# A change to a kernel

A Trainium2 kernel in raw Bass. Each change is traced through the code before it is run; then its result is given, and at the end why.

## The inputs

From the reference program:

~~~python
D_MODEL = 1024
BATCH = 1
SEQ = 256
DEPTH = 2
CHUNK = 64
N_BRANCH = 4
W_BRANCH = 512
LRU_HEADS = 8
LRU_BLOCK = W_BRANCH // LRU_HEADS
LRU_CONV = 4
LRU_C = 8.0
SWA_HEADS = 8
SWA_KV_HEADS = 2
SWA_HEAD_DIM = W_BRANCH // SWA_HEADS
SWA_WINDOW = 128
SWA_PREV_CHUNKS = SWA_WINDOW // CHUNK - 1
ROPE_THETA = 10000.0
MLSTM_HEADS = 4
MLSTM_HEAD_DIM = W_BRANCH // MLSTM_HEADS
CONV_WIDTH = 31
D_FF = 2816
FFN_RESIDUAL = 0.5
PLE_DIM = 256
N_NORMS = 4
LN_EPS = 1e-5
DEEPNORM_ALPHA = (2 * DEPTH) ** 0.25
DEEPNORM_BETA = (8 * DEPTH) ** -0.25
MASK_VALUE = -1e30
_COLS = (W_BRANCH, W_BRANCH,
         SWA_HEADS * SWA_HEAD_DIM, SWA_KV_HEADS * SWA_HEAD_DIM, SWA_KV_HEADS * SWA_HEAD_DIM,
         W_BRANCH, W_BRANCH, W_BRANCH, W_BRANCH, MLSTM_HEADS, MLSTM_HEADS,
         W_BRANCH, W_BRANCH,
         N_BRANCH * D_MODEL)
SPLIT_POINTS = tuple(int(c) for c in np.cumsum(_COLS)[:-1])
N_IN = int(sum(_COLS))
MLSTM_F_COL = SPLIT_POINTS[9]
~~~

The reference program's inputs, by name, type and shape:

~~~text
x: float32 [1, 256, 1024]
p: float32 [2, 1, 256, 256]
ln_g: float32 [2, 4, 1024]
ln_b: float32 [2, 4, 1024]
ffn_w_in: float32 [2, 2, 1024, 5632]
ffn_w_out: float32 [2, 2, 2816, 1024]
w_in: float32 [2, 1024, 8968]
b_in: float32 [2, 8968]
conv_w: float32 [2, 4, 512]
conv_b: float32 [2, 512]
w_rg: float32 [2, 2, 8, 64, 64]
b_rg: float32 [2, 2, 512]
lru_lambda: float32 [2, 512]
sinks: float32 [2, 8]
dw_w: float32 [2, 31, 512]
dw_b: float32 [2, 512]
cln_g: float32 [2, 512]
cln_b: float32 [2, 512]
w_br: float32 [2, 4, 512, 1024]
w_out: float32 [2, 1024, 1024]
ple_w: float32 [2, 256, 1024]
ple_gate_w: float32 [2, 1024, 1024]
ple_gate_b: float32 [2, 1024]
~~~

## The kernel

This version passes the check below. Parts that the changes do not touch are left out, as marked.

~~~python
from contextlib import ExitStack
import numpy as np
import concourse.bass as bass
from concourse import mybir
F32 = mybir.dt.float32
F32R = mybir.dt.float32r
ALU = mybir.AluOpType
ACT = mybir.ActivationFunctionType
AX_X = mybir.AxisListType.X
P = 128
DEPTH = 2
T = 256
TT = T // P
D = 1024
KD = D // P
DFF = 2816
NFF = DFF // 256
W = 512
KW = W // P
NB = 4
L = 64
NCH = T // L
PAD = L
TAPS = 31
LTAPS = 4
HEADS_C = 4
ALPHA = float((2 * DEPTH) ** 0.25)
EPS = 1e-5
MASKED = -1e30
RING = 3
SLOT = 2048
A_X, A_Y, B_Q, B_K, B_V = 0, 512, 1024, 1536, 1664
C_Q, C_K, C_V, C_O, C_I, C_F = 1792, 2304, 2816, 3328, 3840, 3844
D_A, D_G, GATES = 3848, 4360, 4872
N_IN = 8968
GROUPS = [D_G, D_A, A_X, A_Y, C_Q, C_K, C_V, C_O, B_Q, "kv"]
ORDER = [0, 2, 1, 3]
STEP_SLOT = (0, 1, 0, 1)
CONV_OPS = TAPS * KW
BY_TOKENS = [(0, 0), (0, 1), (1, 0), (1, 1)]
BY_COLUMNS = [(0, 0), (1, 0), (0, 1), (1, 1)]
FFN_CHUNKS = 3 * NFF
AT_FFN1 = 0
AT_IN = AT_FFN1 + FFN_CHUNKS
AT_STEP = AT_IN + 2 * len(GROUPS)
AT_OUT = AT_STEP + 3 * 2 * NB
AT_FFN2 = AT_OUT + 4
AT_PW = AT_FFN2 + FFN_CHUNKS
AT_PG = AT_PW + 1
CHUNKS = AT_PG + 4
PC_IN = 0
PC_K2 = 70
PC_CW, PC_CB, PC_RG, PC_LAM = 72, 88, 92, 100
PC_DB, PC_CG, PC_CLB = 104, 108, 112
ROWS0 = 116
PC_DW = 116
PC_G = PC_DW + TAPS * KW
PC_B = PC_G + 32
PCN = PC_B + 32
K_ID, K_TRI, K_ROT, K_COS, K_SIN, K_SEL, K_ONE = 0, 128, 256, 384, 640, 896, 1408
K_N = K_ONE + 256
def bias_col(off):
    return PC_IN + (off // P if off < C_I else 30 + (off - D_A) // P)
# ... lines 64 to 81 left out
def build(nc, x, p, ln_g, ln_b, ffn_w_in, ffn_w_out, w_in, b_in, conv_w, conv_b, w_rg, b_rg,
# ... lines 83 to 85 left out
    with ctx:
        def sb(name, shape, dt=F32):
            return ctx.enter_context(nc.sbuf_tensor(name, shape, dt))
        def sem(name):
            return ctx.enter_context(nc.semaphore(name))
        raw = sb("raw", [P, RING, SLOT])
        whi = sb("whi", [P, RING, SLOT], F32R)
        wlo = sb("wlo", [P, RING, SLOT], F32R)
        xtok = sb("xtok", [P, TT, D])
# ... lines 95 to 100 left out
        xhi = sb("xhi", [P, KD, PAD + T], F32R)
# ... lines 102 to 106 left out
        S = sb("S", [P, 8, 1024])
        kc = sb("kc", [P, K_N])
# ... lines 109 to 128 left out
        ones_d = sb("ones_d", [P, P])
# ... lines 130 to 134 left out
        def s4(i):
            return S[:, i, :].rearrange("p (m t) -> p m t", m=KW)
# ... lines 137 to 144 left out
        PT = S[:, 4:6, :].rearrange("p a (h j) -> p a h j", h=8)
# ... lines 146 to 149 left out
        ps = ctx.enter_context(nc.psum_tensor("ps", [P, 8, 512], F32))
        ident = kc[:, K_ID:K_ID + P]
        raw_full = [sem(f"raw_full{i}") for i in range(RING)]
# ... lines 153 to 167 left out
        chunk_used = sem("chunk_used")
# ... lines 169 to 171 left out
        ident_in = sem("ident_in")
# ... lines 173 to 220 left out
        pg_done = sem("pg_done")
# ... lines 222 to 242 left out
        var_made = sem("var_made")
        vec_step = sem("vec_step")
        vw_made = sem("vw_made")
        whi_made = sem("whi_made")
        wlo_made = sem("wlo_made")
        xT_made = sem("xT_made")
        x_in = sem("x_in")
        xhat_T = sem("xhat_T")
        xhat_made = sem("xhat_made")
        xhi_made = sem("xhi_made")
        xlo_made = sem("xlo_made")
        xtok_made = sem("xtok_made")
        z_made = sem("z_made")
        zs_made = sem("zs_made")
        phi = bhi[:, 0, 0:2, :]
        plo = blo[:, 0, 0:2, :]
        block = ctx.enter_context(nc.Block())
        @block.sync
        def _(sp):
            def chunk(c, src, shape, j=0):
                slot = c % RING
                if not (isinstance(j, int) and c < RING):
                    sp.wait_ge(wlo_made, RING * j + (c - RING + 1))
                n = int(np.prod(shape))
                dst = raw[:, slot, 0:n]
                if len(shape) == 2:
                    dst = dst.rearrange("p (k n) -> p k n", k=shape[0])
                elif len(shape) == 3:
                    dst = dst.rearrange("p (k u n) -> p k u n", k=shape[0], u=shape[1])
                for u in range(2):
                    a = (slice(None), slice(None), u) if len(shape) == 3 else \
                        (slice(None), slice(u * shape[0] // 2, (u + 1) * shape[0] // 2))
                    sp.dma_start(dst[a], src[a]).then_inc(raw_full[slot], 16)
            def tiles(w, k0, kn, c0, cn):
                return w.rearrange("(k p) n -> p k n", p=P)[:, k0:k0 + kn, c0:c0 + cn]
            def ffn(c0, l, f):
                win = ffn_w_in[l, f].rearrange("(k p) (u n) -> p k u n", p=P, u=2)
                wout = ffn_w_out[l, f].rearrange("(k p) n -> p k n", p=P)
                def gate_up(c, j, kk, jj=0):
                    chunk(c, win[:, 4 * kk:4 * kk + 4, :, bass.ts(j, 256)], (4, 2, 256), jj)
                gate_up(c0, 0, 0)
                gate_up(c0 + 1, 0, 1)
                gate_up(c0 + 2, 1, 0)
                gate_up(c0 + 3, 1, 1)
                chunk(c0 + 4, wout[:, 0:2, :], (2, 1024))
                with sp.Fori(1, NFF - 1) as j:
                    gate_up(c0 + 2, j + 1, 0, j)
                    gate_up(c0 + 3, j + 1, 1, j)
                    chunk(c0 + 4, wout[:, bass.ts(j, 2), :], (2, 1024), j)
                chunk(c0 + 32, wout[:, 2 * (NFF - 1):2 * NFF, :], (2, 1024))
            for t in range(TT):
                sp.dma_start(xtok[:, t, :], x[0, P * t:P * t + P, :]).then_inc(x_in, 16)
            sp.dma_start(kc[:, K_ID:K_ID + P], consts[:, K_ID:K_ID + P]).then_inc(ident_in, 16)
            for l in range(DEPTH):
                base = l * CHUNKS
                ffn(base + AT_FFN1, l, 0)
                for g, off in enumerate(GROUPS):
                    for kk in range(2):
                        c = base + AT_IN + 2 * g + kk
# ... lines 302 to 314 left out
                    for cg in range(2):
                        chunk(c, tiles(w_out[l], 4 * kk, 4, cg * W, W), (4, W))
                        c += 1
                ffn(base + AT_FFN2, l, 1)
                chunk(base + AT_PW, tiles(ple_w[l], 0, 2, 0, D), (2, D))
                c = base + AT_PG
                for kk in range(2):
                    for cg in range(2):
                        chunk(c, tiles(ple_gate_w[l], 4 * kk, 4, cg * W, W), (4, W))
                        c += 1
            sp.wait_ge(xtok_made, 8 * DEPTH - 1)
            sp.dma_start(out[0, 0:P, :], xtok[:, 0, :]).then_inc(out_done, 16)
            for h in range(2):
                sp.wait_ge(last_made, h + 1)
                sp.dma_start(out[0, P:T, W * h:W * h + W], xtok[:, 1, W * h:W * h + W]).then_inc(out_done, 16)
            sp.wait_ge(out_done, 48)
        @block.gpsimd
        def _(pool):
            step = [0]
            def link(ins):
                step[0] += 1
                ins.then_inc(pool_step, 1)
                pool.wait_ge(pool_step, step[0])
            def load_gb(l, i):
                for dst, src in ((g_bc, ln_g), (b_bc, ln_b)):
                    pool.dma_start(dst[:, :], src[l, i:i + 1, :].to_broadcast([P, D])).then_inc(gb_in, 16)
            def load_layer(l):
                for par in range(2):
                    a = 64 * par
                    pool.dma_start(
                        wbd[a:a + 64, :, a:a + 64],
                        w_rg[l].rearrange("g (m q) i j -> q i (g m) j", q=2)[par]).then_inc(lay_in, 16)
                pool.dma_start(wif[:, :, :], w_in[l].rearrange("(k p) n -> p k n", p=P)[:, :, C_I:C_I + 8]).then_inc(lay_in, 16)
                pool.dma_start(bif[:, :], b_in[l:l + 1, C_I:C_I + 8].rearrange("o (g h) -> (o h) g", g=2),
                               allow_slow_non_contiguous=True).then_inc(lay_in, 16)
                pool.dma_start(cvb[:, :], b_in[l:l + 1, C_V:C_V + W].to_broadcast([P, W])).then_inc(lay_in, 16)
                pool.dma_start(bvb[:, :], b_in[l:l + 1, B_V:B_V + P].to_broadcast([P, P])).then_inc(lay_in, 16)
                pool.dma_start(snk[:, :], sinks[l:l + 1, :].to_broadcast([P, 8])).then_inc(lay_in, 16)
            nc.gpsimd.memset(xhi[:, :, 0:PAD].bitcast(F32), 0.0)
            nc.gpsimd.memset(xlo[:, :, 0:PAD].bitcast(F32), 0.0)
            nc.gpsimd.memset(half[:, :], -0.5)
            nc.gpsimd.memset(ones_d[:, :], 1.0 / W)
            link(nc.gpsimd.memset(wbd[:, :, :], 0.0))
            for l in range(DEPTH):
                prow = S[:, 2 + 3 * l:5 + 3 * l, 0:P]
                def row(tile, a, n, src):
                    pool.dma_start(prow[a:a + n, tile, :], src.rearrange("(r c) -> r c", c=P)).then_inc(rows_in[l], 16)
                row(0, PC_IN, 30, b_in[l, 0:C_I])
                row(0, PC_IN + 30, 40, b_in[l, D_A:N_IN])
# ... lines 364 to 376 left out
                row(2, 32, 32, ln_b[l].rearrange("n c -> (n c)"))
            pool.dma_start(kc[:, K_ID + P:], consts[:, K_ID + P:]).then_inc(consts_in, 16)
            load_gb(0, 0)
            load_layer(0)
            for l in range(DEPTH):
                for i in range(4):
# ... lines 383 to 395 left out
                    for t in range(TT if nn < 4 * DEPTH - 1 else 1):
                        pool.wait_ge(xhat_made, 3 * nn + 2 * t + 1)
                        link(nc.gpsimd.tensor_tensor(xtok[:, t, :], r[:, t, :], g_bc[:, :], ALU.mult))
                        ins = nc.gpsimd.tensor_tensor(xtok[:, t, :], xtok[:, t, :], b_bc[:, :], ALU.add)
                        ins.then_inc(xtok_made, 1)
                    if nn < 4 * DEPTH - 1:
                        pool.wait_ge(xtok_made, 2 * (nn + 1))
                        if i == 0:
                            pool.wait_ge(sc_made, l + 1)
# ... lines 405 to 409 left out
        def _(act):
            made = [0]
            step = [0]
            def link(ins):
                step[0] += 1
                ins.then_inc(act_step, 1)
                act.wait_ge(act_step, step[0])
            def hi(c, j=0, kv=False):
                slot = c % RING
                act.wait_ge(raw_full[slot], 32 * (c // RING + 1) + 32 * j)
                if c >= RING:
                    act.wait_ge(chunk_used, c - RING + 1 + RING * j)
                if kv:
                    src = raw[:, slot, 0:1024].rearrange("p (k n) -> p k n", k=4)
                    dst = whi[:, slot, 0:1536].rearrange("p (k n) -> p k n", k=4)
                    for h in range(2):
                        for u in range(2):
                            nc.scalar.copy(dst[:, :, 128 * h + 64 * u:128 * h + 64 * u + 64],
                                           src[:, :, 64 * h:64 * h + 64])
                    nc.scalar.copy(dst[:, :, 256:384], src[:, :, 128:256]).then_inc(whi_made, 1)
                else:
                    nc.scalar.copy(whi[:, slot, :], raw[:, slot, :]).then_inc(whi_made, 1)
            def his(upto, kv=()):
                while made[0] < min(upto, DEPTH * CHUNKS):
                    hi(made[0], kv=made[0] in kv)
                    made[0] += 1
            def ffn(c0, n0, middle=None):
                def group(n, c, par, j=0):
                    act.wait_ge(gate0_done, n + 1)
                    nc.scalar.activation(sil[:, 0, :], ps[:, 0, 0:256], ACT.Silu).then_inc(silu_made, 1)
                    act.wait_ge(chunk_used, c + 1 + RING * j)
                    nc.scalar.activation(sil[:, 1, :], ps[:, 1, 0:256], ACT.Silu).then_inc(silu_made, 1)
                    act.wait_ge(h_made, 2 * n + 2)
                    nc.scalar.copy(hhi[:, par, :, :], hf[:, :, :]).then_inc(hhi_made, 1)
                his(c0 + 4)
                c = made[0]
                group(n0, c0 + 1, 0)
                if middle is not None:
                    middle()
                with act.Fori(0, (NFF - 1) // 2) as j:
                    for u in range(2):
                        hi(c + 3 * u, 2 * j)
                        hi(c + 3 * u + 1, 2 * j)
                        group(2 * j + (n0 + 1 + u), c0 + 3 + 3 * u, (1 + u) % 2, 2 * j)
                        hi(c + 3 * u + 2, 2 * j)
                made[0] += FFN_CHUNKS - 3
            def split_x(n, l=None, i=None):
                for b in range(4):
                    act.wait_ge(xhat_T, 4 * n + b + 1)
                    if l is None:
                        ins = nc.scalar.copy(xhi[:, 2 * b:2 * b + 2, PAD:PAD + T],
                                             ps[:, 2 + b, :].rearrange("p (k t) -> p k t", k=2))
                    else:
                        for k in (2 * b, 2 * b + 1):
                            g = PC_G + 8 * i + k
                            ins = nc.scalar.activation(xhi[:, k, PAD:PAD + T],
                                                       ps[:, 2 + b, 256 * (k % 2):256 * (k % 2) + 256], ACT.Identity,
                                                       scale=pc[:, l, g:g + 1], bias=pc[:, l, g + 32:g + 33])
                    ins.then_inc(xhi_made, 1)
            def evac(l, dst, func, col, bank, signal, tiles=KW):
                for m in range(tiles):
                    ins = nc.scalar.activation(dst[:, m, :], ps[:, bank + m // 2, 256 * (m % 2):256 * (m % 2) + 256],
                                               func, bias=pc[:, l, col + m:col + m + 1])
                ins.then_inc(signal, 1)
            def flat(bank, n):
                return ps[:, bank:bank + n, :].rearrange("p a b -> p (a b)")
            his(1)
            split_x(0)
            for l in range(DEPTH):
                base = l * CHUNKS
                kv = (base + AT_STEP - 2, base + AT_STEP - 1)
                ffn(base + AT_FFN1, 2 * l * NFF)
                his(base + AT_IN + 3)
                if l == 0:
# ... lines 484 to 488 left out
                def group(g):
                    his(base + AT_IN + 2 * g + 4, kv)
                    act.wait_ge(chunk_used, base + AT_IN + 2 * g + 2)
                    his(base + AT_IN + 2 * g + 5, kv)
                group(0)
# ... lines 494 to 533 left out
                for s in range(8):
# ... lines 535 to 564 left out
                    if s == 5:
# ... lines 566 to 572 left out
                        ins.then_inc(bD_made, 1)
                        act.wait_ge(chunk_used, base + AT_STEP + 12)
                        act.wait_ge(bD_made, l + 1)
                        nc.scalar.copy(bhi[:, 1, :, :], s4(1)).then_inc(bhi_made, 1)
                for h in range(2):
                    act.wait_ge(prod_made, 8 * l + 7 + h)
                    nc.scalar.copy(xhi[:, 4 * h:4 * h + 4, PAD:PAD + T], merged[:, 4 * h:4 * h + 4, :]).then_inc(mhi_made, 1)
                    his(base + AT_OUT + 2 + h)
                his(base + AT_FFN2 + 3)
                split_x(4 * l + 2, l, 1)
                def embed():
                    act.wait_ge(pT_made, l + 1)
                    nc.scalar.copy(phi, S[:, 3, 512:1024].rearrange("p (k t) -> p k t", k=2)).then_inc(phi_made, 1)
                ffn(base + AT_FFN2, (2 * l + 1) * NFF, embed)
                his(base + AT_PW + 3)
                split_x(4 * l + 3, l, 2)
                his(base + CHUNKS)
                for a, (t, c) in enumerate(BY_COLUMNS):
                    act.wait_ge(z_made, 4 * l + a + 1)
                    z = S[:, 5 + t, W * c:W * c + W]
                    nc.scalar.activation(z, z, ACT.Sigmoid).then_inc(zs_made, 1)
                    if a == 0:
                        his(base + CHUNKS + 1)
                    if a == 2:
                        his(base + CHUNKS + 2)
                if l + 1 < DEPTH:
                    his(base + CHUNKS + 3)
                    split_x(4 * l + 4, l, 3)
        @block.vector
        def _(dve):
            made = [0]
            step = [0]
            def link(ins):
                step[0] += 1
                ins.then_inc(vec_step, 1)
                dve.wait_ge(vec_step, step[0])
            def lo(c, j=0, kv=False):
                slot = c % RING
                dve.wait_ge(whi_made, c + 1 + RING * j)
                if kv:
                    src = raw[:, slot, 0:1024].rearrange("p (k n) -> p k n", k=4)
                    high = whi[:, slot, 0:1536].rearrange("p (k n) -> p k n", k=4)
                    dst = wlo[:, slot, 0:1536].rearrange("p (k n) -> p k n", k=4)
                    for a, b, w in [(0, 0, 64), (64, 0, 64), (128, 64, 64), (192, 64, 64), (256, 128, 128)]:
                        ins = nc.vector.tensor_tensor(dst[:, :, a:a + w], src[:, :, b:b + w],
                                                      high[:, :, a:a + w].bitcast(F32), ALU.subtract)
                    ins.then_inc(wlo_made, 1)
                else:
                    nc.vector.tensor_tensor(wlo[:, slot, :], raw[:, slot, :], whi[:, slot, :].bitcast(F32),
                                            ALU.subtract).then_inc(wlo_made, 1)
            def los(upto, kv=()):
                while made[0] < min(upto, DEPTH * CHUNKS):
                    lo(made[0], kv=made[0] in kv)
                    made[0] += 1
            def ffn(c0, n0, middle=None):
                def group(n, par):
                    if not (isinstance(n, int) and n == 0):
                        dve.wait_ge(hlo_made, n)
                    for q in range(2):
                        dve.wait_ge(silu_made, 2 * n + q + 1)
                        nc.vector.scalar_tensor_tensor(hf[:, q, :], sil[:, q, :], 0.5, ps[:, q, 256:512],
                                                       ALU.mult, ALU.mult).then_inc(h_made, 1)
                    dve.wait_ge(hhi_made, n + 1)
                    nc.vector.tensor_tensor(hlo[:, par, :, :], hf[:, :, :], hhi[:, par, :, :].bitcast(F32),
                                            ALU.subtract).then_inc(hlo_made, 1)
                los(c0 + 4)
                c = made[0]
                group(n0, 0)
                if middle is not None:
                    middle()
                with dve.Fori(0, (NFF - 1) // 2) as j:
                    for u in range(2):
                        lo(c + 3 * u, 2 * j)
                        lo(c + 3 * u + 1, 2 * j)
                        group(2 * j + (n0 + 1 + u), (1 + u) % 2)
                        lo(c + 3 * u + 2, 2 * j)
                made[0] += FFN_CHUNKS - 3
            def make_xT(n, l=None, i=None):
                def low(b):
                    nc.vector.tensor_tensor(xlo[:, 2 * b:2 * b + 2, PAD:PAD + T], xT[:, 2 * b:2 * b + 2, :],
                                            xhi[:, 2 * b:2 * b + 2, PAD:PAD + T].bitcast(F32),
                                            ALU.subtract).then_inc(xlo_made, 1)
                for b in range(4):
                    dve.wait_ge(xhi_made, 4 * n + b + 1)
                    if l is None:
                        ins = nc.vector.tensor_copy(wide[:, W * b:W * b + W], ps[:, 2 + b, :])
                    else:
                        for k in (2 * b, 2 * b + 1):
                            g = PC_G + 8 * i + k
                            ins = nc.vector.tensor_scalar(xT[:, k, :], ps[:, 2 + b, 256 * (k % 2):256 * (k % 2) + 256],
                                                          pc[:, l, g:g + 1], pc[:, l, g + 32:g + 33], ALU.mult, ALU.add)
                    ins.then_inc(xT_made, 1)
                    dve.wait_ge(xT_made, 4 * n + b + 1)
                    low(b)
            def half_of(a, t, c):
                return a[:, t, W * c:W * c + W]
            def norm(l, i, quarters, upto):
                nn = 4 * l + i
                if nn == 0:
                    dve.wait_ge(x_in, 32)
                else:
                    dve.wait_ge(xtok_made, 2 * nn)
                def normalise(t):
                    dve.wait_ge(rstd_made, 2 * nn + t + 1)
                    for c in range(1 + t):
                        part = r[:, t, :] if t == 0 else half_of(r, t, c)
                        nc.vector.tensor_scalar(part, part, mv[:, t, 0:1], rstd[:, t:t + 1],
                                                ALU.subtract, ALU.mult).then_inc(xhat_made, 1)
                for a, (t, c, make) in enumerate(quarters):
                    make()
                    ins = nc.vector.bn_stats(stats[:, t, c, :], half_of(r, t, c))
                    if c == 1:
                        link(ins)
                        nc.vector.bn_aggr(mv[:, t, :], stats[:, t, :, :].rearrange("p a b -> p (a b)")).then_inc(var_made, 1)
                    if a == 2:
                        normalise(0)
                normalise(1)
                los(upto)
                if nn < 4 * DEPTH - 1:
                    make_xT(nn + 1, l, i)
            def residual(t, c, acc):
                link(nc.vector.scalar_tensor_tensor(half_of(r, t, c), half_of(xtok, t, c), ALPHA, acc,
                                                    ALU.mult, ALU.add))
            def ffn_quarters(n, last_chunk):
                def make(a, t, c):
                    if a < 3:
                        dve.wait_ge(down_done, 3 * n + a + 1)
                    else:
                        dve.wait_ge(chunk_used, last_chunk + 1)
                    residual(t, c, ps[:, 4 + 2 * t + c, :])
                return [(t, c, lambda a=a, t=t, c=c: make(a, t, c)) for a, (t, c) in enumerate(BY_TOKENS)]
            def log1p(t, s, e, q, pl, between=None):
                link(nc.vector.tensor_scalar(s, e, 2.0, None, ALU.add))
                link(nc.vector.reciprocal(q, s))
                link(nc.vector.tensor_tensor(s, e, q, ALU.mult))
                link(nc.vector.tensor_tensor(q, s, s, ALU.mult))
                link(nc.vector.tensor_scalar(pl, q, 1.0 / 15, None, ALU.mult))
                if between is not None:
                    between()
                for k in (13, 11, 9, 7, 5, 3):
                    link(nc.vector.scalar_tensor_tensor(pl, pl, 1.0 / k, q, ALU.add, ALU.mult))
                link(nc.vector.scalar_tensor_tensor(t, pl, 1.0, s, ALU.add, ALU.mult))
# ... lines 715 to 728 left out
            def branch_low(slot, src, count):
                dve.wait_ge(bhi_made, count)
                nc.vector.tensor_tensor(blo[:, slot, :, :], src, bhi[:, slot, :, :].bitcast(F32),
                                        ALU.subtract).then_inc(blo_made, 1)
            def merged_low(l, h):
                dve.wait_ge(mhi_made, 2 * l + h + 1)
                nc.vector.tensor_tensor(xlo[:, 4 * h:4 * h + 4, PAD:PAD + T], merged[:, 4 * h:4 * h + 4, :],
                                        xhi[:, 4 * h:4 * h + 4, PAD:PAD + T].bitcast(F32),
                                        ALU.subtract).then_inc(mlo_made, 1)
                los(l * CHUNKS + AT_OUT + 2 + h)
            def parameters():
                for l in range(DEPTH):
                    dve.wait_ge(prow_T, l + 1)
                    nc.vector.tensor_copy(pc[:, l, 0:ROWS0], ps[:, 2 + l, 0:ROWS0])
                    nc.vector.tensor_copy(pc[:, l, ROWS0:PC_G], ps[:, 2 + l, P:P + TAPS * KW])
                    nc.vector.tensor_copy(pc[:, l, PC_G:PCN], ps[:, 2 + l, 2 * P:2 * P + 64]).then_inc(pc_made, 1)
            def decay_arguments():
                dve.wait_ge(pc_made, DEPTH)
                for l in range(DEPTH):
                    lam = pc[:, l, PC_LAM:PC_LAM + 4]
                    link(nc.vector.tensor_scalar(spt[:, 0, 4 * l:4 * l + 4], lam, -1.0, None, ALU.mult))
                    link(nc.vector.tensor_scalar(spt[:, 5, 4 * l:4 * l + 4], spt[:, 0, 4 * l:4 * l + 4], 0.0, None, ALU.max))
                    ins = nc.vector.tensor_tensor(spt[:, 0, 4 * l:4 * l + 4], spt[:, 0, 4 * l:4 * l + 4], lam, ALU.max)
                    if l + 1 < DEPTH:
                        link(ins)
                    else:
                        ins.then_inc(lam_abs, 1)
            def recurrence_rates():
                dve.wait_ge(lam_exp, 1)
                log1p(spt[:, 4, :], spt[:, 2, :], spt[:, 1, :], spt[:, 3, :], spt[:, 4, :])
                link(nc.vector.tensor_scalar(spt[:, 4, :], spt[:, 4, :], 2.0, None, ALU.mult))
                link(nc.vector.tensor_tensor(spt[:, 4, :], spt[:, 4, :], spt[:, 5, :], ALU.add))
                nc.vector.tensor_scalar(lam4[:, :, :].rearrange("p l m -> p (l m)"), spt[:, 4, :], -8.0, None,
                                        ALU.mult).then_inc(lam_made, 1)
            los(1)
            make_xT(0)
            for l in range(DEPTH):
                base = l * CHUNKS
                kv = (base + AT_STEP - 2, base + AT_STEP - 1)
                ffn(base + AT_FFN1, 2 * l * NFF)
                los(base + AT_IN + 1)
                if l == 0:
                    parameters()
# ... lines 772 to 774 left out
                def group(g):
                    los(base + AT_IN + 2 * g + 4, kv)
                    dve.wait_ge(chunk_used, base + AT_IN + 2 * g + 2)
                los(base + AT_IN + 3, kv)
                dve.wait_ge(if_done, l + 1)
# ... lines 780 to 977 left out
                def mixed(a, t, c):
                    if t == 0:
                        dve.wait_ge(mix_done, 2 * l + c + 1)
                    else:
                        dve.wait_ge(chunk_used, base + AT_FFN2 - 1 + c)
                    residual(t, c, ps[:, 4 + 2 * t + c, :])
                norm(l, 1, [(t, c, lambda a=a, t=t, c=c: mixed(a, t, c)) for a, (t, c) in enumerate(BY_COLUMNS)],
                     base + AT_FFN2 + 2)
                def embed():
                    pT = S[:, 3, 512:1024]
                    dve.wait_ge(p_turned, l + 1)
                    nc.vector.tensor_copy(pT, ps[:, 2, :]).then_inc(pT_made, 1)
                    dve.wait_ge(phi_made, l + 1)
                    nc.vector.tensor_tensor(plo, pT.rearrange("p (k t) -> p k t", k=2), phi.bitcast(F32),
                                            ALU.subtract).then_inc(plo_made, 1)
                ffn(base + AT_FFN2, (2 * l + 1) * NFF, embed)
                los(base + AT_PW + 1)
                norm(l, 2, ffn_quarters(2 * l + 1, base + AT_PW - 1), base + AT_PW + 2)
                los(base + CHUNKS)
                dve.wait_ge(pb_in, 16 * (l + 1))
                def gate(a):
                    t, c = BY_COLUMNS[a]
                    if t == 0:
                        dve.wait_ge(pg_done, 2 * l + c + 1)
                    else:
                        dve.wait_ge(chunk_used, base + CHUNKS - 1 + c)
                    nc.vector.tensor_tensor(S[:, 5 + t, W * c:W * c + W], ps[:, 2 + 2 * t + c, :],
                                            S[:, 4, W * c:W * c + W], ALU.add).then_inc(z_made, 1)
                def embedded(a, t, c):
                    if a == 0:
                        gate(0)
                    if a < 3:
                        gate(a + 1)
                    if a == 0:
                        los(base + CHUNKS + 1)
                    e = S[:, 5 + t, W * c:W * c + W]
                    dve.wait_ge(zs_made, 4 * l + a + 1)
                    link(nc.vector.tensor_tensor(e, e, ps[:, 6 * t + c, :], ALU.mult))
                    residual(t, c, e)
                norm(l, 3, [(t, c, lambda a=a, t=t, c=c: embedded(a, t, c)) for a, (t, c) in enumerate(BY_COLUMNS)],
                     base + CHUNKS + 2)
            dve.wait_ge(gb_in, 32 * 4 * DEPTH)
# ... lines 1020 to 1025 left out
        def _(pe):
            xh, xl = xhi[:, :, PAD:PAD + T], xlo[:, :, PAD:PAD + T]
            def mm3(dst, a_hi, a_lo, b_hi, b_lo, start, stop):
                nc.tensor.matmul(dst, a_hi, b_hi, start=start, stop=False, skip_group_check=True)
                nc.tensor.matmul(dst, a_hi, b_lo, start=False, stop=False, skip_group_check=True)
                return nc.tensor.matmul(dst, a_lo, b_hi, start=False, stop=stop, skip_group_check=True)
            def weights(c, k, n):
                slot = c % RING
                return [w[:, slot, 0:k * n].rearrange("p (k n) -> p k n", k=k) for w in (whi, wlo)]
            def chunk_ready(c, j=0):
                pe.wait_ge(wlo_made, c + 1 + RING * j)
            def x_ready(n, k):
                pe.wait_ge(xlo_made, 4 * n + k // 2 + 1)
            def x_high(n, k):
                pe.wait_ge(xhi_made, 4 * n + k // 2 + 1)
            def fresh_chunk(c, kk, n, cols, banks, first, last, signal=None):
                chunk_ready(c)
                for pair in range(2):
                    x_high(n, 4 * kk + 2 * pair)
                    for m in range(4):
                        for k in (2 * pair, 2 * pair + 1):
                            x = xh[:, 4 * kk + k, :]
                            nc.tensor.matmul(banks[m], cols(whi, k, m), x, start=first and k == 0 and m % 2 == 0,
                                             stop=False, skip_group_check=True)
                            nc.tensor.matmul(banks[m], cols(wlo, k, m), x, start=False, stop=False, skip_group_check=True)
                for m in range(4):
                    for k in range(4):
                        if m == 0 and k % 2 == 0:
                            x_ready(n, 4 * kk + k)
                        ins = nc.tensor.matmul(banks[m], cols(whi, k, m), xl[:, 4 * kk + k, :], start=False,
                                               stop=last and k == 3, skip_group_check=True)
                    if m == 1 and signal is not None:
                        ins.then_inc(signal, 1)
                ins.then_inc(chunk_used, 1)
            def cm_chunk(c, kk, bank, bh, bl, first=True, last=True, fresh=None):
                if fresh is not None:
                    slot = c % RING
# ... lines 1063 to 1075 left out
            def tm_chunk(c, kk, kn, bank, cgs, ah, al, first, last, signal=None):
                w, v = weights(c, kn, W * len(cgs))
                for t in range(TT):
                    for i, cg in enumerate(cgs):
                        for k in range(kn):
                            ins = mm3(ps[:, bank + 2 * t + cg, :],
                                      ah(kk + k)[:, P * t:P * t + P], al(kk + k)[:, P * t:P * t + P],
                                      w[:, k, W * i:W * i + W], v[:, k, W * i:W * i + W],
                                      start=first and k == 0, stop=last and k == kn - 1)
                        if (t, cg) != (1, 1) and signal is not None:
                            ins.then_inc(signal, 1)
                ins.then_inc(chunk_used, 1)
            def tm_one(c, kk, bank, cg, signal=None, fresh=None):
                chunk_ready(c)
                w, v = weights(c, 4, W)
                for t in range(TT):
                    if t == 1 and fresh is not None:
                        x_ready(*fresh)
                    for k in range(4):
                        ins = mm3(ps[:, bank + 2 * t + cg, :], xh[:, 4 * kk + k, P * t:P * t + P],
                                  xl[:, 4 * kk + k, P * t:P * t + P], w[:, k, :], v[:, k, :],
                                  start=kk == 0 and k == 0, stop=kk == 1 and k == 3)
                    if t == 0 and signal is not None:
                        ins.then_inc(signal, 1)
                ins.then_inc(chunk_used, 1)
            def ffn(c0, n0, version, middle=None, late=None):
                def gate_up(n, c, j=0, fresh=False):
                    if fresh:
                        if n > 0:
                            pe.wait_ge(h_made, 2 * n)
                        for kk in range(2):
                            slot = (c + kk) % RING
                            fresh_chunk(c + kk, kk, version,
                                        lambda w, k, m: w[:, slot, W * k + 256 * (m % 2) + P * (m // 2):
                                                          W * k + 256 * (m % 2) + P * (m // 2) + P],
                                        [ps[:, m // 2, 256 * (m % 2):256 * (m % 2) + 256] for m in range(4)],
                                        kk == 0, kk == 1, gate0_done if kk == 1 else None)
                        return
                    for kk in range(2):
                        chunk_ready(c + kk, j)
                        w, v = [a[:, (c + kk) % RING, :].rearrange("p (k u n) -> p k u n", k=4, u=2) for a in (whi, wlo)]
                        for q in range(2):
                            if kk == 0 and not (isinstance(n, int) and n == 0):
                                pe.wait_ge(h_made, 2 * n + q - 1)
                            for u in range(2):
                                for k in range(4):
                                    ins = mm3(ps[:, q, 256 * u:256 * u + 256],
                                              w[:, k, u, P * q:P * q + P], v[:, k, u, P * q:P * q + P],
                                              xh[:, 4 * kk + k, :], xl[:, 4 * kk + k, :],
                                              start=kk == 0 and u == 0 and k == 0, stop=kk == 1 and k == 3)
                            if kk == 1 and q == 0:
                                ins.then_inc(gate0_done, 1)
                        ins.then_inc(chunk_used, 1)
                def down(n, c, par, first, last, j=0, signal=None):
                    pe.wait_ge(hlo_made, n + 1)
                    chunk_ready(c, j)
                    tm_chunk(c, 0, 2, 4, (0, 1), lambda k: hhi[:, par, k, :], lambda k: hlo[:, par, k, :],
                             first, last, signal)
                gate_up(n0, c0, fresh=True)
                if middle is not None:
                    middle()
                gate_up(n0 + 1, c0 + 2)
                down(n0, c0 + 4, 0, True, False)
                with pe.Fori(0, (NFF - 3) // 2) as j:
                    for u in range(2):
                        gate_up(2 * j + (n0 + 2 + u), c0 + 5 + 3 * u, 2 * j)
                        down(2 * j + (n0 + 1 + u), c0 + 7 + 3 * u, (1 + u) % 2, False, False, 2 * j)
                if late is not None:
                    late()
                gate_up(n0 + NFF - 1, c0 + 3 * (NFF - 1) - 1)
                down(n0 + NFF - 2, c0 + 3 * (NFF - 1) + 1, (NFF - 2) % 2, False, False)
                down(n0 + NFF - 1, c0 + FFN_CHUNKS - 1, (NFF - 1) % 2, False, True, signal=down_done)
            def turn_x(n, src):
                for t in range(TT):
                    for k in range(KD):
                        if n > 0 and (k == 0 or t == 1 and k == 4):
                            pe.wait_ge(xhat_made, 3 * (n - 1) + 1 + t + (k > 0))
                        if n > 0 and n % 4 == 0 and t == 0 and k == 4:
                            pe.wait_ge(z_made, n)
                        ins = nc.tensor.transpose(ps[:, 2 + k // 2, 256 * (k % 2) + P * t:256 * (k % 2) + P * t + P],
                                                  src[:, t, P * k:P * k + P], ident)
                        if t == 1 and k % 2 == 1:
                            ins.then_inc(xhat_T, 1)
            def parameters():
                for l in range(DEPTH):
                    prow = S[:, 2 + 3 * l:5 + 3 * l, 0:P]
                    pe.wait_ge(rows_in[l], 256)
                    nc.tensor.transpose(ps[:, 2 + l, 0:ROWS0], prow[0:ROWS0, 0, :], ident[0:ROWS0, 0:ROWS0])
                    nc.tensor.transpose(ps[:, 2 + l, P:P + TAPS * KW], prow[0:TAPS * KW, 1, :],
                                        ident[0:TAPS * KW, 0:TAPS * KW])
                    nc.tensor.transpose(ps[:, 2 + l, 2 * P:2 * P + 64], prow[0:64, 2, :],
                                        ident[0:64, 0:64]).then_inc(prow_T, 1)
            pe.wait_ge(ident_in, 16)
            pe.wait_ge(x_in, 32)
            turn_x(0, xtok)
            for l in range(DEPTH):
                base = l * CHUNKS
                nn = 4 * l
                ffn(base + AT_FFN1, 2 * l * NFF, nn, late=parameters if l == 0 else None)
                if l == 0:
                    pe.wait_ge(pc_made, DEPTH)
                turn_x(nn + 1, r)
# ... lines 1178 to 1213 left out
                def mm(dst, a, b, start=True, stop=True):
                    return nc.tensor.matmul(dst, a, b, start=start, stop=stop, skip_group_check=True)
# ... lines 1216 to 1339 left out
                def embedding_input():
                    pe.wait_ge(p_in, 16 * (l + 1))
                    for k in range(2):
                        for t in range(TT):
                            ins = nc.tensor.transpose(ps[:, 2, 256 * k + P * t:256 * k + P * t + P],
                                                      S[:, 3, 256 * t + P * k:256 * t + P * k + P], ident)
                    ins.then_inc(p_turned, 1)
                ffn(base + AT_FFN2, (2 * l + 1) * NFF, nn + 2, middle=embedding_input)
                def embedding(t):
                    w, v = weights(base + AT_PW, 2, D)
                    for cg in range(2):
                        for k in range(2):
                            ins = mm3(ps[:, 6 * t + cg, :], phi[:, k, P * t:P * t + P], plo[:, k, P * t:P * t + P],
                                      w[:, k, W * cg:W * cg + W], v[:, k, W * cg:W * cg + W], start=k == 0, stop=k == 1)
                    return ins
                chunk_ready(base + AT_PW)
                pe.wait_ge(plo_made, l + 1)
                pe.wait_ge(h_made, 2 * (2 * l + 2) * NFF)
                embedding(0)
                turn_x(nn + 3, r)
                embedding(1).then_inc(chunk_used, 1)
                for kk in range(2):
                    for cg in range(2):
                        if kk == 0:
                            x_ready(nn + 3, 2)
                        tm_one(base + AT_PG + 2 * kk + cg, kk, 2, cg, pg_done if kk == 1 else None,
                               fresh=(nn + 3, 4 + 2 * cg) if kk == 0 else None)
                if l + 1 < DEPTH:
                    turn_x(nn + 4, r)
_INS = ["x", "p", "ln_g", "ln_b", "ffn_w_in", "ffn_w_out", "w_in", "b_in", "conv_w", "conv_b", "w_rg",
        "b_rg", "lru_lambda", "sinks", "dw_w", "dw_b", "cln_g", "cln_b", "w_br", "w_out", "ple_w",
        "ple_gate_w", "ple_gate_b"]
def kernel(**inputs):
    import concourse.bacc as bacc
    from concourse.bass_utils import run_bass_kernel_spmd
    nc = bacc.Bacc("TRN2", target_bir_lowering=False, num_devices=1)
    arrays = {f"in_{n}": np.ascontiguousarray(inputs[n]) for n in _INS}
    arrays["in_consts"] = constants()
    args = [nc.dram_tensor(n, a.shape, mybir.dt.from_np(a.dtype), kind="ExternalInput").ap()
            for n, a in arrays.items()]
    out = nc.dram_tensor("out_x", (1, T, D), F32, kind="ExternalOutput").ap()
    build(nc, *args, out)
    got = run_bass_kernel_spmd(nc, [arrays], core_ids=[0])
    return got.results[0]["out_x"]
~~~

## The check

Each version is built for the chip and then run in the instruction-level simulator with its race detector on. The run must end, and the outputs must be finite and agree with the reference within bounds. A version can fail by a data race, a semaphore race, a deadlock, NaN or inf, wrong values, a read of memory that it has not written, or a refusal by the build. The simulator fills memory that was never written with NaN and refuses most reads of bytes that still belong to an earlier tile.

## Change 1, to the kernel above

~~~diff
--- before.py
+++ after.py
@@ -246,7 +246,11 @@
         whi_made = sem("whi_made")
         wlo_made = sem("wlo_made")
         xT_made = sem("xT_made")
-        x_in = sem("x_in")
+        x_in = [sem(f"x_in{t}") for t in range(TT)]
+        head_in = [sem(f"head_in{i}") for i in range(4)]
+        head_hi = sem("head_hi")
+        head_lo = sem("head_lo")
+        ones_made = sem("ones_made")
         xhat_T = sem("xhat_T")
         xhat_made = sem("xhat_made")
         xhi_made = sem("xhi_made")
@@ -261,6 +265,12 @@
         def _(sp):
             def chunk(c, src, shape, j=0):
                 slot = c % RING
+                if isinstance(j, int) and c < 2:
+                    dst = raw[:, slot, :].rearrange("p (k u n) -> p k u n", k=4, u=2)
+                    for h in range(2):
+                        for u in range(2):
+                            sp.dma_start(dst[:, 2 * h:2 * h + 2, u], src[:, 2 * h:2 * h + 2, u]).then_inc(head_in[2 * c + h], 16)
+                    return
                 if not (isinstance(j, int) and c < RING):
                     sp.wait_ge(wlo_made, RING * j + (c - RING + 1))
                 n = int(np.prod(shape))
@@ -290,9 +300,9 @@
                     gate_up(c0 + 3, j + 1, 1, j)
                     chunk(c0 + 4, wout[:, bass.ts(j, 2), :], (2, 1024), j)
                 chunk(c0 + 32, wout[:, 2 * (NFF - 1):2 * NFF, :], (2, 1024))
+            sp.dma_start(kc[:, K_ID:K_ID + P], consts[:, K_ID:K_ID + P]).then_inc(ident_in, 16)
             for t in range(TT):
-                sp.dma_start(xtok[:, t, :], x[0, P * t:P * t + P, :]).then_inc(x_in, 16)
-            sp.dma_start(kc[:, K_ID:K_ID + P], consts[:, K_ID:K_ID + P]).then_inc(ident_in, 16)
+                sp.dma_start(xtok[:, t, :], x[0, P * t:P * t + P, :]).then_inc(x_in[t], 16)
             for l in range(DEPTH):
                 base = l * CHUNKS
                 ffn(base + AT_FFN1, l, 0)
@@ -318,8 +328,8 @@
                 ffn(base + AT_FFN2, l, 1)
                 chunk(base + AT_PW, tiles(ple_w[l], 0, 2, 0, D), (2, D))
                 c = base + AT_PG
-                for kk in range(2):
-                    for cg in range(2):
+                for cg in range(2):
+                    for kk in range(2):
                         chunk(c, tiles(ple_gate_w[l], 4 * kk, 4, cg * W, W), (4, W))
                         c += 1
             sp.wait_ge(xtok_made, 8 * DEPTH - 1)
@@ -350,10 +360,10 @@
                 pool.dma_start(cvb[:, :], b_in[l:l + 1, C_V:C_V + W].to_broadcast([P, W])).then_inc(lay_in, 16)
                 pool.dma_start(bvb[:, :], b_in[l:l + 1, B_V:B_V + P].to_broadcast([P, P])).then_inc(lay_in, 16)
                 pool.dma_start(snk[:, :], sinks[l:l + 1, :].to_broadcast([P, 8])).then_inc(lay_in, 16)
+            nc.gpsimd.memset(ones_d[:, :], 1.0 / W).then_inc(ones_made, 1)
             nc.gpsimd.memset(xhi[:, :, 0:PAD].bitcast(F32), 0.0)
             nc.gpsimd.memset(xlo[:, :, 0:PAD].bitcast(F32), 0.0)
             nc.gpsimd.memset(half[:, :], -0.5)
-            nc.gpsimd.memset(ones_d[:, :], 1.0 / W)
             link(nc.gpsimd.memset(wbd[:, :, :], 0.0))
             for l in range(DEPTH):
                 prow = S[:, 2 + 3 * l:5 + 3 * l, 0:P]
@@ -416,7 +426,7 @@
                 act.wait_ge(act_step, step[0])
             def hi(c, j=0, kv=False):
                 slot = c % RING
-                act.wait_ge(raw_full[slot], 32 * (c // RING + 1) + 32 * j)
+                act.wait_ge(raw_full[slot], 32 * (c // RING + (slot == 2)) + 32 * j)
                 if c >= RING:
                     act.wait_ge(chunk_used, c - RING + 1 + RING * j)
                 if kv:
@@ -473,8 +483,23 @@
                 ins.then_inc(signal, 1)
             def flat(bank, n):
                 return ps[:, bank:bank + n, :].rearrange("p a b -> p (a b)")
-            his(1)
-            split_x(0)
+            def head(i):
+                act.wait_ge(head_in[i], 32)
+                nc.scalar.copy(whi[:, i // 2, 1024 * (i % 2):1024 * (i % 2) + 1024],
+                               raw[:, i // 2, 1024 * (i % 2):1024 * (i % 2) + 1024]).then_inc(whi_made if i % 2 else head_hi, 1)
+            def first_x(b):
+                act.wait_ge(xhat_T, b + 1)
+                nc.scalar.copy(xhi[:, 2 * b:2 * b + 2, PAD:PAD + T],
+                               ps[:, 2 + b, :].rearrange("p (k t) -> p k t", k=2)).then_inc(xhi_made, 1)
+            first_x(0)
+            head(0)
+            first_x(1)
+            head(1)
+            first_x(2)
+            head(2)
+            first_x(3)
+            head(3)
+            made[0] = 2
             for l in range(DEPTH):
                 base = l * CHUNKS
                 kv = (base + AT_STEP - 2, base + AT_STEP - 1)
@@ -591,9 +616,7 @@
                     act.wait_ge(z_made, 4 * l + a + 1)
                     z = S[:, 5 + t, W * c:W * c + W]
                     nc.scalar.activation(z, z, ACT.Sigmoid).then_inc(zs_made, 1)
-                    if a == 0:
-                        his(base + CHUNKS + 1)
-                    if a == 2:
+                    if a == 1:
                         his(base + CHUNKS + 2)
                 if l + 1 < DEPTH:
                     his(base + CHUNKS + 3)
@@ -669,7 +692,8 @@
             def norm(l, i, quarters, upto):
                 nn = 4 * l + i
                 if nn == 0:
-                    dve.wait_ge(x_in, 32)
+                    for t in range(TT):
+                        dve.wait_ge(x_in[t], 16)
                 else:
                     dve.wait_ge(xtok_made, 2 * nn)
                 def normalise(t):
@@ -760,8 +784,20 @@
                 link(nc.vector.tensor_tensor(spt[:, 4, :], spt[:, 4, :], spt[:, 5, :], ALU.add))
                 nc.vector.tensor_scalar(lam4[:, :, :].rearrange("p l m -> p (l m)"), spt[:, 4, :], -8.0, None,
                                         ALU.mult).then_inc(lam_made, 1)
-            los(1)
+            def head_low(i):
+                if i % 2 == 0:
+                    dve.wait_ge(head_hi, i // 2 + 1)
+                else:
+                    dve.wait_ge(whi_made, i // 2 + 1)
+                part = slice(1024 * (i % 2), 1024 * (i % 2) + 1024)
+                nc.vector.tensor_tensor(wlo[:, i // 2, part], raw[:, i // 2, part], whi[:, i // 2, part].bitcast(F32),
+                                        ALU.subtract).then_inc(wlo_made if i % 2 else head_lo, 1)
+            head_low(0)
+            head_low(1)
             make_xT(0)
+            head_low(2)
+            head_low(3)
+            made[0] = 2
             for l in range(DEPTH):
                 base = l * CHUNKS
                 kv = (base + AT_STEP - 2, base + AT_STEP - 1)
@@ -1000,16 +1036,18 @@
                     if t == 0:
                         dve.wait_ge(pg_done, 2 * l + c + 1)
                     else:
-                        dve.wait_ge(chunk_used, base + CHUNKS - 1 + c)
+                        dve.wait_ge(chunk_used, base + AT_PG + 2 * c + 2)
                     nc.vector.tensor_tensor(S[:, 5 + t, W * c:W * c + W], ps[:, 2 + 2 * t + c, :],
                                             S[:, 4, W * c:W * c + W], ALU.add).then_inc(z_made, 1)
                 def embedded(a, t, c):
                     if a == 0:
                         gate(0)
-                    if a < 3:
-                        gate(a + 1)
-                    if a == 0:
+                        gate(1)
+                    if a == 2:
                         los(base + CHUNKS + 1)
+                        gate(2)
+                    if a == 3:
+                        gate(3)
                     e = S[:, 5 + t, W * c:W * c + W]
                     dve.wait_ge(zs_made, 4 * l + a + 1)
                     link(nc.vector.tensor_tensor(e, e, ps[:, 6 * t + c, :], ALU.mult))
@@ -1039,8 +1077,13 @@
             def x_high(n, k):
                 pe.wait_ge(xhi_made, 4 * n + k // 2 + 1)
             def fresh_chunk(c, kk, n, cols, banks, first, last, signal=None):
-                chunk_ready(c)
+                if n > 0:
+                    chunk_ready(c)
                 for pair in range(2):
+                    if n == 0 and pair == 0:
+                        pe.wait_ge(head_lo, kk + 1)
+                    elif n == 0:
+                        chunk_ready(c)
                     x_high(n, 4 * kk + 2 * pair)
                     for m in range(4):
                         for k in (2 * pair, 2 * pair + 1):
@@ -1147,6 +1190,8 @@
                 down(n0 + NFF - 1, c0 + FFN_CHUNKS - 1, (NFF - 1) % 2, False, True, signal=down_done)
             def turn_x(n, src):
                 for t in range(TT):
+                    if n == 0:
+                        pe.wait_ge(x_in[t], 16)
                     for k in range(KD):
                         if n > 0 and (k == 0 or t == 1 and k == 4):
                             pe.wait_ge(xhat_made, 3 * (n - 1) + 1 + t + (k > 0))
@@ -1165,9 +1210,14 @@
                                         ident[0:TAPS * KW, 0:TAPS * KW])
                     nc.tensor.transpose(ps[:, 2 + l, 2 * P:2 * P + 64], prow[0:64, 2, :],
                                         ident[0:64, 0:64]).then_inc(prow_T, 1)
+            def keep_busy(count):
+                for _ in range(count):
+                    nc.tensor.matmul(ps[:, 7, 0:P], ones_d[:, :], ones_d[:, :], start=True, stop=True, skip_group_check=True)
+            pe.wait_ge(ones_made, 1)
+            keep_busy(8)
             pe.wait_ge(ident_in, 16)
-            pe.wait_ge(x_in, 32)
             turn_x(0, xtok)
+            keep_busy(8)
             for l in range(DEPTH):
                 base = l * CHUNKS
                 nn = 4 * l
@@ -1358,12 +1408,11 @@
                 embedding(0)
                 turn_x(nn + 3, r)
                 embedding(1).then_inc(chunk_used, 1)
-                for kk in range(2):
-                    for cg in range(2):
-                        if kk == 0:
-                            x_ready(nn + 3, 2)
-                        tm_one(base + AT_PG + 2 * kk + cg, kk, 2, cg, pg_done if kk == 1 else None,
-                               fresh=(nn + 3, 4 + 2 * cg) if kk == 0 else None)
+                for cg in range(2):
+                    for kk in range(2):
+                        if cg == 0:
+                            x_ready(nn + 3, 4 * kk + 2)
+                        tm_one(base + AT_PG + 2 * cg + kk, kk, 2, cg, pg_done if kk == 1 else None)
                 if l + 1 < DEPTH:
                     turn_x(nn + 4, r)
 _INS = ["x", "p", "ln_g", "ln_b", "ffn_w_in", "ffn_w_out", "w_in", "b_in", "conv_w", "conv_b", "w_rg",
~~~

### Trace

1. The hunks in order.
 - Semaphores: `x_in` becomes a list; `head_in[4]`, `head_hi`, `head_lo`, `ones_made` are new.
 - SP `chunk`: chunks 0 and 1 load as halves of `raw` slots 0 and 1 on `head_in`. The identity load moves first. Gate weights are ordered `cg` outer, `kk` inner.
 - Pool: the `ones_d` memset goes first and increments `ones_made`.
 - ACT: the `raw_full` threshold changes; `head` and `first_x` replace `his(1)` and `split_x(0)`; prefetch in the gate section moves to `a == 1`.
 - DVE: `x_in` waits, `head_low`, the `gate` threshold, the placement of `gate` and `los`.
 - PE: waits in `fresh_chunk` and `turn_x`, `keep_busy` on bank 7, and the gate-matmul loop with `fresh=` dropped.

2. Do the `raw_full` counts still match? Chunks 0 and 1 leave `raw_full[0]` and `raw_full[1]` at 0. Chunk 3 brings slot 0 to 32, and `32 * (3 // 3 + 0)` is 32. Chunk 2 brings slot 2 to 32, and `32 * (0 + 1)` is 32. A middle case, slot 1 chunk 34, is the 11th load there on `raw_full[1]`; `34 // 3` is 11. Loop chunks start at `c0 + 2`, so the `c < 2` branch never sees a register. The counts agree.

3. Do the half loads cover what is read? `src[:, 2h:2h+2, u]` has shape [128, 2, 256], as does the destination. In the `(k u n)` layout half h spans columns 1024h to 1024h+1023. Each `head_in` gets two increments of 16, and `head` waits for 32. Those bytes are complete before the copy.

4. Head semaphores. ACT: `head(0)` makes `head_hi` 1, `head(1)` makes `whi_made` 1, `head(2)` makes `head_hi` 2, `head(3)` makes `whi_made` 2. DVE waits for `head_hi` 1, `whi_made` 1, then 2 and 2, and raises `head_lo` and `wlo_made` in the same pattern. After `made[0] = 2`, `hi(2)` gives `whi_made` 3, which `lo(2)` awaits. SP's chunk 3 waits for `wlo_made` 1, raised only after both halves of slot 0 are subtracted on the FIFO Vector queue. No cycle appears: ACT needs only `xhat_T` and `head_in`, and PE's `turn_x(0)` needs only loads and, ahead of them, `ones_made`, which Pool's first memset raises.

5. PE `fresh_chunk` with n = 0: pair 0 reads k = 0, 1, that is, columns 0 to 1023, after `head_lo >= kk + 1`; pair 1 runs after `chunk_ready(c)`. Accumulation order is unchanged. Printed calls with version 0 are only layer 0's first FFN. cm_chunk's body is partly left out.

6. `keep_busy`: does it read unwritten `ones_d` or upset bank 7? `pe.wait_ge(ones_made, 1)` follows the memset. fp32 operands in SBUF and a 128-column fp32 output are legal for TensorE. Bank 7 has no earlier reader, and `down` later starts its own group there with `start=True`, on the same engine, whose matmuls the Trainium skill's TensorE page says complete in program order. Closed.

7. `turn_x(0)` waits `x_in[t]` at 16 before reading `xtok[:, t]`, and `ident_in` precedes it. `norm` waits for both `x_in` entries. Nothing stale.

8. Gate weights by index: SP loads c = AT_PG + 2cg + kk with rows `4 * kk` and columns `cg * W`; PE consumes `base + AT_PG + 2 * cg + kk` with the same pair. `pg_done` rises at cg 0 then cg 1, matching `2 * l + c + 1`. For t = 1 the last chunk of column c is AT_PG + 2c + 1, so `chunk_used >= base + AT_PG + 2 * c + 2` is exact.

9. Does moving `gate(3)` to a = 3 endanger `turn_x(nn + 4)`? Its t = 0, k = 0..3 transposes overwrite banks 2 and 3, read by gates 0 and 2, both before `normalise(0)`. For k = 4, `pe.wait_ge(z_made, n)` needs 4(l+1), so gates 1 and 3 are past. ACT's prefetch of chunk CHUNKS+1 needs `chunk_used >= base + CHUNKS - 1`, which PE reaches without it. DVE's `los(base + CHUNKS + 1)` at a = 2 follows ACT's work at a = 1, whose `z_made` came from `gate(1)`. No deadlock.

10. What did the removed `fresh=` wait guard? `turn_x(nn + 3, r)` writes banks `2 + k // 2`, namely 2, 3, 4, 5. ACT's `split_x(4 * l + 3, l, 2)` reads `ps[:, 2 + b, ...]`, and DVE's `make_xT` reads the same bank before `low(b)` raises `xlo_made` to 4n + b + 1. `tm_one` writes `ps[:, bank + 2 * t + cg, :]` with bank = 2.
 - Before: cg = 0, kk = 0, at t = 1 ran `x_ready(nn + 3, 4)`, requiring `xlo_made` 4n + 3, so bank 4 had been read.
 - After: cg = 0, kk = 0 runs `x_ready(nn + 3, 2)`, requiring only 4n + 2. That releases banks 2 and 3. At t = 0 the write is to bank 2, which is safe. At t = 1 it is to bank 4 with `start=True`, and no wait stands between.

11. Could another wait order that bank 4 write? `tm_one` first calls `chunk_ready(base + AT_PG)`, needing `wlo_made` AT_PG + 1 past base. DVE makes that chunk in `norm(l, 2, ..., base + AT_PW + 2)`, since AT_PG = AT_PW + 1, and `los(upto)` runs before `make_xT`. ACT likewise runs `his(base + AT_PW + 3)` before `split_x`. Neither implies that block b = 2 was read. `embedding(1)` adds no wait. The next wait, `x_ready(nn + 3, 6)`, comes at kk = 1, after bank 4 is written.

12. Operand values for kk = 0 are sound: `xlo` blocks 0 and 1 are ready. The defect is the bank alone. With `xlo_made` at 4n + 2, DVE may still be reading bank 4 for `xT[:, 4:6]` and ACT for `xhi`. Twelve matmuls at t = 0 may delay the write but do not order it. The PSUM page of the Trainium skill makes same-bank, same-quadrant access by two engines a collision, and asks for a semaphore guard per bank. At cg = 1, `xlo_made` 4n + 4 has already been met, so banks 3 and 5 are safe.

13. Weighing: start-up, counters and weight reordering all close. The unordered overwrite of PSUM bank 4 against the reads of `split_x` and `make_xT` remains, first met in layer 0 with n = 3. Timing may let the reads finish earlier and keep values right, but a race detector should report the missing order. The forecast is a data race.

Verdict before the run: it fails with a data race (chance of passing: 7 in 100).

### Result

The version failed with a data race.

~~~text
PsumBankConflict: PSUM bank conflict (core 0): PE WRITE(ps) and the earlier Activation READ(ps) both use PSUM bank 4, partitions 0-31, and nothing orders them: the earlier instruction is Activation instruction #322 and engine PE is only synchronized with Activation instructions through #320.
Prior Instruction I-1431 : ACT Activation out=[dt.float32r@xhi_set+1664:[[2560, 128], [1, 256]]] in=[dt.float32@ps_set+2304:[[4096, 128], [1, 256]], dt.float32@pc_set+293:[[608, 128], [1, 1]], dt.float32@pc_set+261:[[608, 128], [1, 1]], 0] func=ActivationFunctionType.Identity  update:S[xhi_made]++1
Current Instruction I-7913 :  PE Matmult out=[dt.float32@ps_set+2048:[[4096, 128], [1, 512]]] in=[dt.float32r@whi_set+2048:[[6144, 128], [1, 512]], dt.float32r@xhi_set+192:[[2560, 128], [1, 128]]] start_tensor_calc=True stop_tensor_calc=False tile_size=(128, 128) tile_position=(0, 0) 
~~~

## Trying a fix

Step 10 found this. Write offset 2048 is bank 4 with `xhi` offset 192: `t == 1`, k = 0. Read #322 at 2304 is block 2's second `split_x` activation; PE's order reaches only #320, block 1. The write needs `xlo_made` 4n + 3, so `fresh` returns there.

~~~diff
--- before.py
+++ after.py
@@ -1413,5 +1413,6 @@
                         if cg == 0:
                             x_ready(nn + 3, 4 * kk + 2)
-                        tm_one(base + AT_PG + 2 * cg + kk, kk, 2, cg, pg_done if kk == 1 else None)
+                        tm_one(base + AT_PG + 2 * cg + kk, kk, 2, cg, pg_done if kk == 1 else None,
+                               fresh=(nn + 3, 4) if cg == 0 and kk == 0 else None)
                 if l + 1 < DEPTH:
                     turn_x(nn + 4, r)
~~~

`x_ready(nn + 3, 4)` now precedes the first bank 4 write. `low(2)` raises that count after `xT_made`, which follows `xhi_made`, so both readers are ordered. Banks 3 and 5 come after `x_ready(nn + 3, 6)`. No deadlock should arise: `make_xT` needs only `turn_x(nn + 3, r)` and ACT, and the chunks it waits behind need no gate matmul. The left-out lines and the reordered start-up could still hide another fault. Chance of passing: 92 in 100.

The patched version passed the check.

The run confirms the patch: with the wait back, the detector finds no unordered bank use and the outputs agree, though the patched version was not run on a chip. It cures the fault with the one wait needed and keeps the reordered gate weights, start-up and `keep_busy`. It gives up only the freedom of the `t == 1` matmuls of cg = 0, kk = 0 to start before block 2 is evacuated and its low part is made in `xlo`.

## Why change 1 failed

The deciding rule, that uses of one PSUM bank by different engines must be ordered where they touch the same 32-partition quadrant, is in the message and on the PSUM page of the Trainium skill. Before the change, `fresh=(nn + 3, 4 + 2 * cg) if kk == 0 else None` guarded bank 4 at cg = 0 and bank 5 at cg = 1. By that page an overlap on a chip raises `PSUM_COLLISION` and spoils reads.

The trace in hindsight. The forecast of a data race was right. Steps 10 to 12 decided it and hold: step 10 compared the two wait values, step 11 ruled out `chunk_ready` and `embedding(1)` as substitutes, and step 12 confined the defect to the bank. The message confirms layer 0 and the ACT read; the DVE read named in step 12 is not in the message. The patched version keeps the start-up, `keep_busy` and gate reordering, and its pass supports the closures in steps 2 to 9. Step 5 noted `cm_chunk` as partly left out, but the finding did not rest on it.

To carry over. When a matmul loop over PSUM banks is reordered or one of its waits is dropped, list for each output bank the earlier uses by other engines and recompute the semaphore value that releases it; a wait sufficient for the operands may not release the output bank.
